# MoE experts with more than 128 tokens: the selection-mark tile is shared between the two-block path and its nested overflow blocks

A Trainium2 kernel in Tile, reviewed for correctness before it was run.

## The reference

~~~python
import math
import jax, jax.numpy as jnp
from jax import lax
import numpy as np
D_MODEL = 1024
BATCH = 1
SEQ = 256
DEPTH = 2
N_MIXERS = 2
BLOCK_Q = 128
DA_HEADS = 8
DA_HEAD_DIM = 64
SB_HEADS = 16
SB_HEAD_DIM = 64
REL_BUCKETS = 32
REL_MAX_DIST = 128
MOE_GROUPS = 4
MOE_EXPERTS_PER_GROUP = 8
MOE_TOP_K = 2
MOE_HIDDEN = 512
N_EXPERTS = MOE_GROUPS * MOE_EXPERTS_PER_GROUP
DEEPNORM_ALPHA = (2 * DEPTH) ** 0.25
DEEPNORM_BETA = (8 * DEPTH) ** -0.25
LN_EPS = 1e-5
RMS_EPS = 1e-6
NEG_INF = -1e30
N_DA_LAYERS = (DEPTH + 1) // 2
N_SB_LAYERS = DEPTH // 2
kernel_name = "hybrid_diffattn_stickbreak_hmoe_deepnorm"
def layer_norm(x, g, b):
    xf = x.astype(jnp.float32)
    mu = jnp.mean(xf, axis=-1, keepdims=True)
    xc = xf - mu
    var = jnp.mean(xc * xc, axis=-1, keepdims=True)
    return (xc * lax.rsqrt(var + LN_EPS) * g.astype(jnp.float32) + b.astype(jnp.float32)).astype(x.dtype)
def rel_bucket(q_pos, k_pos):
    n = jnp.maximum(q_pos[:, None] - k_pos[None, :], 0)
    max_exact = REL_BUCKETS // 2
    nf = jnp.maximum(n, 1).astype(jnp.float32)
    large = max_exact + (jnp.log(nf / max_exact) / math.log(REL_MAX_DIST / max_exact)
                         * (REL_BUCKETS - max_exact)).astype(jnp.int32)
    large = jnp.minimum(large, REL_BUCKETS - 1)
    return jnp.where(n < max_exact, n, large)
def diff_attention(x, wq, wk, wv, wo, lq1, lk1, lq2, lk2, subln_g, rel_table, layer_idx):
    b, s, _ = x.shape
    q = (x @ wq).reshape(b, s, DA_HEADS, 2, DA_HEAD_DIM)
    k = (x @ wk).reshape(b, s, DA_HEADS, 2, DA_HEAD_DIM)
    v = (x @ wv).reshape(b, s, DA_HEADS, 2 * DA_HEAD_DIM)
    lam_init = 0.8 - 0.6 * math.exp(-0.3 * layer_idx)
    f32 = jnp.float32
    lam = (jnp.exp(jnp.sum(lq1.astype(f32) * lk1.astype(f32)))
           - jnp.exp(jnp.sum(lq2.astype(f32) * lk2.astype(f32))) + lam_init)
    k_pos = jnp.arange(s)
    scale = DA_HEAD_DIM ** -0.5
    g = subln_g.astype(f32)
    def block(i):
        start = i * BLOCK_Q
        qb = lax.dynamic_slice_in_dim(q, start, BLOCK_Q, axis=1)
        q_pos = start + jnp.arange(BLOCK_Q)
        bias = jnp.transpose(rel_table[rel_bucket(q_pos, k_pos)], (2, 0, 1)).astype(f32)
        logits = jnp.einsum('bqhcd,bkhcd->bhcqk', qb, k).astype(f32) * scale + bias[None, :, None]
        causal = k_pos[None, :] <= q_pos[:, None]
        logits = jnp.where(causal, logits, NEG_INF)
        p = jax.nn.softmax(logits, axis=-1)
        attn = p[:, :, 0] - lam * p[:, :, 1]
        o = jnp.einsum('bhqk,bkhe->bqhe', attn.astype(x.dtype), v).astype(f32)
        o = o * lax.rsqrt(jnp.mean(o * o, axis=-1, keepdims=True) + RMS_EPS) * g
        return (o * (1.0 - lam_init)).astype(x.dtype)
    blocks = lax.map(block, jnp.arange(s // BLOCK_Q))
    o = jnp.moveaxis(blocks, 0, 1).reshape(b, s, DA_HEADS * 2 * DA_HEAD_DIM)
    return o @ wo
def stick_breaking(x, wq, wk, wv, wo):
    b, s, _ = x.shape
    q = (x @ wq).reshape(b, s, SB_HEADS, SB_HEAD_DIM)
    k = (x @ wk).reshape(b, s, SB_HEADS, SB_HEAD_DIM)
    v = (x @ wv).reshape(b, s, SB_HEADS, SB_HEAD_DIM)
    k_pos = jnp.arange(s)
    scale = SB_HEAD_DIM ** -0.5
    def block(i):
        start = i * BLOCK_Q
        qb = lax.dynamic_slice_in_dim(q, start, BLOCK_Q, axis=1)
        q_pos = start + jnp.arange(BLOCK_Q)
        z = jnp.einsum('bqhd,bkhd->bhqk', qb, k).astype(jnp.float32) * scale
        strict = k_pos[None, :] < q_pos[:, None]
        log_fail = jnp.where(strict, jax.nn.log_sigmoid(-z), 0.0)
        later = lax.cumsum(log_fail, axis=3, reverse=True) - log_fail
        w = jnp.where(strict, jnp.exp(jax.nn.log_sigmoid(z) + later), 0.0)
        return jnp.einsum('bhqk,bkhd->bqhd', w.astype(x.dtype), v)
    blocks = lax.map(block, jnp.arange(s // BLOCK_Q))
    o = jnp.moveaxis(blocks, 0, 1).reshape(b, s, SB_HEADS * SB_HEAD_DIM)
    return o @ wo
def hier_moe(x, w_group, b_group, w_expert, b_expert, w1, w3, w2):
    b, s, d = x.shape
    t = b * s
    f32 = jnp.float32
    xt = x.reshape(t, d)
    g_prob = jax.nn.softmax((xt @ w_group + b_group).astype(f32), axis=-1)
    g_gate, g_idx = lax.top_k(g_prob, 1)
    e_logits = (xt @ w_expert + b_expert).astype(f32).reshape(t, MOE_GROUPS, MOE_EXPERTS_PER_GROUP)
    e_logits = jnp.take_along_axis(e_logits, g_idx[:, :, None], axis=1)[:, 0]
    e_prob = jax.nn.softmax(e_logits, axis=-1)
    e_gate, e_idx = lax.top_k(e_prob, MOE_TOP_K)
    e_gate = e_gate / jnp.sum(e_gate, axis=-1, keepdims=True)
    weight = g_gate * e_gate
    expert_id = g_idx * MOE_EXPERTS_PER_GROUP + e_idx
    gates = jnp.sum(jax.nn.one_hot(expert_id, N_EXPERTS, dtype=f32) * weight[..., None], axis=1)
    def step(acc, ew):
        w1e, w3e, w2e, ge = ew
        h = jax.nn.silu(xt @ w1e) * (xt @ w3e)
        return acc + ge[:, None] * (h @ w2e).astype(f32), None
    y, _ = lax.scan(step, jnp.zeros((t, d), f32), (w1, w3, w2, gates.T))
    return y.astype(x.dtype).reshape(b, s, d)
def setup_inputs(seed: int = 0) -> dict:
    key = jax.random.key(seed)
    ks = jax.random.split(key, 26)
    nrm = jax.random.normal
    D = D_MODEL
    da_qk = DA_HEADS * 2 * DA_HEAD_DIM
    da_v = DA_HEADS * 2 * DA_HEAD_DIM
    sb_w = SB_HEADS * SB_HEAD_DIM
    inv = D ** -0.5
    return {
        "x": nrm(ks[0], (BATCH, SEQ, D), jnp.float32),
        "rel_table": 0.5 * nrm(ks[1], (REL_BUCKETS, DA_HEADS), jnp.float32),
        "da_wq": inv * nrm(ks[2], (N_DA_LAYERS, D, da_qk), jnp.float32),
        "da_wk": inv * nrm(ks[3], (N_DA_LAYERS, D, da_qk), jnp.float32),
        "da_wv": DEEPNORM_BETA * inv * nrm(ks[4], (N_DA_LAYERS, D, da_v), jnp.float32),
        "da_wo": DEEPNORM_BETA * da_v ** -0.5 * nrm(ks[5], (N_DA_LAYERS, da_v, D), jnp.float32),
        "da_lq1": 0.1 * nrm(ks[6], (N_DA_LAYERS, DA_HEAD_DIM), jnp.float32),
        "da_lk1": 0.1 * nrm(ks[7], (N_DA_LAYERS, DA_HEAD_DIM), jnp.float32),
        "da_lq2": 0.1 * nrm(ks[8], (N_DA_LAYERS, DA_HEAD_DIM), jnp.float32),
        "da_lk2": 0.1 * nrm(ks[9], (N_DA_LAYERS, DA_HEAD_DIM), jnp.float32),
        "da_subln_g": 1.0 + 0.02 * nrm(ks[10], (N_DA_LAYERS, 2 * DA_HEAD_DIM), jnp.float32),
        "sb_wq": inv * nrm(ks[11], (N_SB_LAYERS, D, sb_w), jnp.float32),
        "sb_wk": inv * nrm(ks[12], (N_SB_LAYERS, D, sb_w), jnp.float32),
        "sb_wv": DEEPNORM_BETA * inv * nrm(ks[13], (N_SB_LAYERS, D, sb_w), jnp.float32),
        "sb_wo": DEEPNORM_BETA * sb_w ** -0.5 * nrm(ks[14], (N_SB_LAYERS, sb_w, D), jnp.float32),
        "ln_mix_g": 1.0 + 0.02 * nrm(ks[15], (DEPTH, D), jnp.float32),
        "ln_mix_b": 0.02 * nrm(ks[16], (DEPTH, D), jnp.float32),
        "ln_ffn_g": 1.0 + 0.02 * nrm(ks[17], (DEPTH, D), jnp.float32),
        "ln_ffn_b": 0.02 * nrm(ks[18], (DEPTH, D), jnp.float32),
        "moe_w_group": inv * nrm(ks[19], (DEPTH, D, MOE_GROUPS), jnp.float32),
        "moe_b_group": 0.01 * nrm(ks[20], (DEPTH, MOE_GROUPS), jnp.float32),
        "moe_w_expert": inv * nrm(ks[21], (DEPTH, D, N_EXPERTS), jnp.float32),
        "moe_b_expert": 0.01 * nrm(ks[22], (DEPTH, N_EXPERTS), jnp.float32),
        "moe_w1": inv * nrm(ks[23], (DEPTH, N_EXPERTS, D, MOE_HIDDEN), jnp.float32),
        "moe_w3": inv * nrm(ks[24], (DEPTH, N_EXPERTS, D, MOE_HIDDEN), jnp.float32),
        "moe_w2": DEEPNORM_BETA * MOE_HIDDEN ** -0.5 * nrm(ks[25], (DEPTH, N_EXPERTS, MOE_HIDDEN, D), jnp.float32),
    }
def reference(x, rel_table, da_wq, da_wk, da_wv, da_wo, da_lq1, da_lk1, da_lq2, da_lk2, da_subln_g,
              sb_wq, sb_wk, sb_wv, sb_wo, ln_mix_g, ln_mix_b, ln_ffn_g, ln_ffn_b,
              moe_w_group, moe_b_group, moe_w_expert, moe_b_expert, moe_w1, moe_w3, moe_w2):
    for layer in range(DEPTH):
        j = layer // N_MIXERS
        if layer % N_MIXERS == 0:
            mix = diff_attention(x, da_wq[j], da_wk[j], da_wv[j], da_wo[j], da_lq1[j], da_lk1[j],
                                 da_lq2[j], da_lk2[j], da_subln_g[j], rel_table, layer)
        else:
            mix = stick_breaking(x, sb_wq[j], sb_wk[j], sb_wv[j], sb_wo[j])
        x = layer_norm(DEEPNORM_ALPHA * x + mix, ln_mix_g[layer], ln_mix_b[layer])
        ffn = hier_moe(x, moe_w_group[layer], moe_b_group[layer], moe_w_expert[layer],
                       moe_b_expert[layer], moe_w1[layer], moe_w3[layer], moe_w2[layer])
        x = layer_norm(DEEPNORM_ALPHA * x + ffn, ln_ffn_g[layer], ln_ffn_b[layer])
    return x
_drawn_inputs = setup_inputs
def setup_inputs(seed=0):
    import zlib
    import numpy as np
    out = dict(_drawn_inputs(seed))
    spreads = {}
    factors = {'da_lq1': 4.922,
     'da_lk2': 7.923,
     'da_subln_g': 5.414,
     'moe_b_group': 21.673,
     'moe_b_expert': 22.063}
    for name, (base, spread) in spreads.items():
        noise = np.random.default_rng([zlib.crc32(name.encode()), seed]).standard_normal(out[name].shape)
        drawn = base * np.exp(spread * noise) if base else spread * noise
        out[name] = __import__('jax').numpy.asarray(drawn.astype(out[name].dtype))
    for name, factor in factors.items():
        out[name] = (out[name] * factor).astype(out[name].dtype)
    return out
~~~

## The kernel before

This version deadlocked:

~~~text
DeadlockException: Deadlock detected!
Tile ohm_2497 (needed by I-2496, BassTileConditionalBlock from kernel.py::894) is waiting for a slot of tag 'ohm' (without tag= or offset=, a tile's tag is its name) of pool 'moe0' (bufs=1); all of that tag's slots are held by ohm_2336.
If the tiles on a line above must be live at the same time, raise bufs= for their tag or give some of them another tag.
  line 1116, in kernel: nc, arrays = _build(inputs)
  line 1111, in _build: with _tile.TileContext(nc) as tc:
~~~

Parts that the change does not touch are left out, as marked.

~~~python
import math
from contextlib import ExitStack
import concourse.bass as bass
import concourse.tile as tile
from concourse import mybir
from concourse._compat import with_exitstack
F32 = mybir.dt.float32
F32R = mybir.dt.float32r
BF = mybir.dt.bfloat16
I32 = mybir.dt.int32
AF = mybir.ActivationFunctionType
OP = mybir.AluOpType
AX = mybir.AxisListType
ET = mybir.EngineType
P = 128
D = 1024
S = 256
NT = S // P
KC = D // P
DEPTH = 2
N_EXP = 32
N_GRP = 4
EPG = 8
HID = 512
BUCKETS = 32
MAX_DIST = 128
ALPHA = (2 * DEPTH) ** 0.25
LAM_INIT = 0.8 - 0.6 * math.exp(0.0)
NEG = -1e30
CAP = 64
GRP = 256 // CAP
VEC = 384
RING = 16
SPLIT = 5
LAST_SPLIT = 27
STAY = ((4, 8, 2, 4), (6, 8, 2, 4))
LATE_SPLIT = 56
PROJ_BANKS = ('ASASAAA', 'ASAAAAA')
WARM_START, WARM_ROUTE, WARM_NORM = 8, 4, 20
@with_exitstack
def trunk(ctx: ExitStack, tc: tile.TileContext, a, out, dbg=None):
    nc = tc.nc
    ctx.enter_context(tc.manual_schedule())
    cp = ctx.enter_context(tc.tile_pool(name="cp", bufs=1))
    pS = ctx.enter_context(tc.tile_pool(name="pS", bufs=2, space=bass.MemoryType.PSUM))
    pA = ctx.enter_context(tc.tile_pool(name="pA", bufs=2, space=bass.MemoryType.PSUM))
    pY = ctx.enter_context(tc.tile_pool(name="pY", bufs=2, space=bass.MemoryType.PSUM))
    dr = ctx.enter_context(tc.tile_pool(name="dr", bufs=1, space=bass.MemoryType.DRAM))
    rg = ctx.enter_context(tc.tile_pool(name="rg", bufs=RING))
    sp = ctx.enter_context(tc.tile_pool(name="sp", bufs=1))
    sm = ctx.enter_context(tc.tile_pool(name="sm", bufs=2))
    wp = ctx.enter_context(tc.tile_pool(name="wp", bufs=1))
    def bankS():
        return pS.tile([P, 2, 512], F32, name="bS")
    def bankA():
        return pA.tile([P, 512], F32, name="bA")
    def bankY():
        return pY.tile([P, 512], F32, name="bY")
    class X:
        @classmethod
        def new(cls):
            cls.x = wp.tile([P, 2048], F32, name="x").rearrange("p (t d) -> p t d", t=NT)
    def blk(i, g, dt=F32):
        return wp.tile([P, 1024], dt, name=f"T{i}").rearrange("p (g n) -> p g n", g=g)
    def load_ring(src, g, w, parts=1):
        t = rg.tile([P, 2048], F32, name="w").rearrange("p (g w) -> p g w", g=g)
        for i in range(0, g, g // parts):
            nc.sync.dma_start(t[:, i:i + g // parts], src[:, i:i + g // parts])
        return lambda i, lo, hi: t[:, i, lo:hi]
    def load_blocks(ids):
        def load(src, g, w):
            n = g // 2
            t = [blk(i, n) for i in ids]
            for i in range(2):
                nc.sync.dma_start(t[i], src[:, i * n:(i + 1) * n])
            return lambda i, lo, hi: t[i // n][:, i % n, lo:hi]
        return load
    def load_rows(src, g, w):
        t = wp.tile([P, 2048], F32, name="x").rearrange("p (g w) -> p g w", g=g)
        nc.sync.dma_start(t, src)
        return lambda i, lo, hi: t[:, i, lo:hi]
    def load_split(tag):
        def load(src, g, w):
            n = w // 512
            t = [sp.tile([P, 512], F32, name=tag, bufs=SPLIT) for _ in range(4)]
# ... lines 86 to 93 left out
    LATE = {(0, 0): "T12", (0, 2): "T38", (0, 3): "T67", (0, 4): "wl", (0, 5): "x", (1, 0): "wh"}
    for layer in range(DEPTH):
# ... lines 96 to 106 left out
        for e in range(N_EXP):
# ... lines 108 to 110 left out
            for j, item in enumerate(((v1[:, 0:4], 4, 512), (v3[:, 0:4], 4, 512), (v1[:, 4:8], 4, 512),
                                      (v3[:, 4:8], 4, 512), (v2[:, 0], 2, 1024), (v2[:, 1], 2, 1024))):
                if e == 0 or (e, j) in LATE:
                    late_items[layer][e, j] = item
                if (e, j) not in LATE:
# ... lines 116 to 120 left out
    def fits(place, key):
        return place == "ring" or key[0] == "moe" and (place == "T12" or key[2] < LAST_SPLIT)
    def refill(names=("ring",), parts=1):
        free.extend(names)
# ... lines 125 to 144 left out
    tab = cp.tile([BUCKETS, 8], F32, name="tab")
    pool0 = ExitStack()
    ph0 = pool0.enter_context(tc.tile_pool(name="at0", bufs=1))
    oneh = ph0.tile([P, VEC], F32, name="aT", bufs=2)[0:BUCKETS]
# ... lines 149 to 156 left out
    zerob = cp.tile([P, P], BF, name="zerob")
# ... lines 158 to 167 left out
    oneb = cp.tile([P, P], BF, name="oneb")
    nc.vector.memset(oneb, 1.0)
    jp = ph0.tile([P, VEC], F32, name="at", bufs=2)[:, 0:P]
    nc.gpsimd.iota(jp, pattern=[[1, P]], base=0, channel_multiplier=-1, allow_small_or_imprecise_dtypes=True)
    ident = cp.tile([P, P], F32, name="ident")
    nc.vector.tensor_scalar(ident, jp, 0.0, None, op0=OP.is_equal)
    identb = cp.tile([P, P], BF, name="identb")
    nc.vector.tensor_scalar(identb, jp, 0.0, None, op0=OP.is_equal)
    upb = cp.tile([P, P], BF, name="upb")
    nc.vector.tensor_scalar(upb, jp, 0.0, None, op0=OP.is_gt)
    tri = cp.tile([P, P], F32R, name="tri")
    nc.vector.tensor_scalar(tri, jp, 0.0, -1.0, op0=OP.is_le, op1=OP.mult)
    ones = cp.tile([P, P], F32R, name="ones")
    nc.vector.tensor_scalar(ones, jp, 0.0, -1.0, op0=OP.mult, op1=OP.add)
    negone = ones.bitcast(F32)
    maskb = cp.tile([P, P], BF, name="maskb")
    nc.vector.tensor_scalar(maskb, jp, 0.0, NEG, op0=OP.is_le, op1=OP.mult)
    scaled = cp.tile([P, P], F32, name="scaled")
    nc.vector.tensor_scalar(scaled, ident, ALPHA, None, op0=OP.mult)
    io = cp.tile([P, 256], F32, name="io")
    nc.gpsimd.iota(io, pattern=[[1, 256]], base=1, channel_multiplier=0, allow_small_or_imprecise_dtypes=True)
    order = cp.tile([P, N_EXP], F32, name="order")
    nc.gpsimd.iota(order, pattern=[[-1, N_EXP]], base=N_EXP, channel_multiplier=0, allow_small_or_imprecise_dtypes=True)
    mhalf = cp.tile([P, 16], F32, name="mhalf")
    nc.vector.memset(mhalf, -0.5)
    wr = cp.tile([P, KC, 36], F32, name="wr")
    rb = cp.tile([P, 36], F32, name="rb")
    gcs = [cp.tile([P, 2, KC], F32, name=f"gc{i}") for i in range(DEPTH)]
    gps = [cp.tile([P, 2, KC], F32, name=f"gp{i}") for i in range(DEPTH)]
    fold = cp.tile([P, 36], F32, name="fold")
# ... lines 198 to 224 left out
    def ln_tiles():
        return [sm.tile([P, 2, 6], F32, name=f"st{t}") for t in range(NT)]
    def ln_scale(st, t):
        mv = sm.tile([P, 2], F32, name="mv")
        rs = sm.tile([P, 1], F32, name="rs")
# ... lines 230 to 248 left out
    def split_next(hold, engines=None):
# ... lines 250 to 256 left out
        wh = sp.tile([P, 512], F32R, name="wh", bufs=SPLIT)
        wl = sp.tile([P, 512], F32R, name="wl", bufs=SPLIT)
        split(wh, wl, hold["w"](k, 0, 512),
              *(engines or hold["engines"][n % 2 + (2 if n >= LATE_SPLIT else 0)]))
        if k == 3:
            refill()
# ... lines 263 to 267 left out
    def attention(layer, ph, ln_ffn):
        xh = sp.tile([P, KC, S], F32R, name="xh")
        xl = sp.tile([P, KC, S], F32R, name="xl")
        nc.scalar.preload_act_table_set("natural_log_exp_and_others")
        def put_x(t, k, ps):
            split(xh[:, k:k + 4, t * P:(t + 1) * P], xl[:, k:k + 4, t * P:(t + 1) * P], ps)
        oh, ol = {}, {}
        if ln_ffn:
            ln_ffn, hold = ln_ffn
        else:
            hold = new_hold(0)
        def put_o(c, ps, scale=None):
            i = c // 4
            if c % 4 == 0:
                oh[i] = sp.tile([P, 4, S], F32R, name="xh") if i else blk(6, 4, F32R)
                ol[i] = sp.tile([P, 4, S], F32R, name="xl") if i else blk(7, 4, F32R)
            dh, dl = oh[i][:, c % 4, :], ol[i][:, c % 4, :]
            if scale is None:
                split(dh, dl, ps)
# ... lines 287 to 297 left out
        def proj_N(ps, sh, sl, k, c, wh, wl, ts=range(NT)):
            for t in ts:
# ... lines 300 to 302 left out
                nc.tensor.matmul(ps[t], sl[:, c, tok], wh, start=False, stop=k == KC - 1)
        run = (diff_heads if layer == 0 else stick_heads)(ph, put_o)
        side = run.plan
        if layer:
# ... lines 307 to 331 left out
        for u in range(32):
# ... lines 333 to 368 left out
            else:
# ... lines 370 to 378 left out
                for kk in range(2):
                    split_next(hold)
                    c = 2 * q + kk
                    if u < 30:
                        proj_N(acc[h], oh[i], ol[i], 4 * i + c, c, *hold["ready"].pop(0))
                    if kk == 0:
                        middle(u)
# ... lines 386 to 401 left out
        def finish_wo(t, cs):
            for c in cs:
                proj_N(acc[1], oh[1], ol[1], 4 + c, c, *hold["ready"][c], ts=[t])
        def turn_z(t, i, copy):
            ps = bankS()[:, 0] if PROJ_BANKS[layer][6] == "S" else bankA()
# ... lines 407 to 423 left out
        yh = sp.tile([P, NT, D], F32R, name="xh")
        yl = sp.tile([P, NT, D], F32R, name="xl")
# ... lines 426 to 435 left out
        nb = sm.tile([P, 1], F32, name="nb")
# ... lines 437 to 449 left out
    def diff_heads(ph, put_o):
        R = Heads()
        turns = [0]
        def wide():
            turns[0] += 1
            return blk(8, 1)[:, 0] if turns[0] % 2 else ph.tile([P, 2 * VEC], F32, name="f3")
        lq = ph.tile([P, VEC], F32, name="aT", bufs=2)[:, 0:256].rearrange("p (i n) -> p i n", i=4)
        for i, nm in enumerate(("da_lq1", "da_lk1", "da_lq2", "da_lk2")):
            nc.sync.dma_start(lq[:, i, :], row(a[nm], 64))
        sg = ph.tile([P, 1], F32, name="sg")
        nc.sync.dma_start(sg, a["da_subln_g"].rearrange("o p -> p o"))
        btr = []
        def spread():
            ps = bankY()
            nc.tensor.matmul(ps[0:8, 0:VEC], tab, oneh, start=True, stop=True)
            vec = ph.tile([P, VEC], F32, name="at", bufs=2)[0:8]
            nc.vector.tensor_copy(vec, ps[0:8, 0:VEC])
            nc.vector.memset(vec[:, 0:P - 1], NEG)
            scr = dr.tile([8, VEC], F32, name="scr")
# ... lines 469 to 477 left out
        nlam = ph.tile([P, 1], F32, name="nlam")
        def prepare():
            pr = ph.tile([P, VEC], F32, name="at", bufs=2)[:, 0:128].rearrange("p (i n) -> p i n", i=2)
            nc.vector.tensor_tensor(pr, lq[:, 0:4:2, :], lq[:, 1:4:2, :], op=OP.mult)
            ls = ph.tile([P, 2], F32, name="ls")
# ... lines 483 to 497 left out
        def s1(h):
# ... lines 499 to 506 left out
            mx = sm.tile([P, 2, NT], F32, name="mx")
            ss = sm.tile([P, 2, NT], F32, name="ss")
# ... lines 509 to 521 left out
        def s2(h):
            p, ss = held.pop(h)
            ri = sm.tile([P, 2, NT], F32, name="ri", bufs=6)
            cf = sm.tile([P, NT], F32, name="cf")
            nc.vector.reciprocal(ri, ss)
            nc.vector.scalar_tensor_tensor(cf, ss[:, 0, :], nlam, ri[:, 1, :], op0=OP.mult, op1=OP.mult)
            at = ph.tile([P, VEC], F32, name="at", bufs=2)
# ... lines 529 to 532 left out
        def s3(h):
# ... lines 534 to 537 left out
            aT = ph.tile([P, VEC], F32, name="aT", bufs=2)
# ... lines 539 to 552 left out
        def norm(i):
            ov = R.o[:, :, (i % 2) * 256:(i % 2) * 256 + 256].rearrange("p t (h n) -> p t h n", h=2)
            sq = wide()[:, 0:512].rearrange("p (t h n) -> p t h n", t=NT, h=2)
            ms = sm.tile([P, NT, 2], F32, name="ms")
# ... lines 557 to 583 left out
    def stick_heads(ph, put_o):
        R = Heads()
# ... lines 586 to 611 left out
        def l2(c):
            zs, z, l = held[c]
            nc.vector.scalar_tensor_tensor(l, z, 0.0, l, op0=OP.max, op1=OP.add)
            lh = blk(8, 1, F32R)[:, 0, 0:2 * VEC] if c % 2 else ph.tile([P, 2 * VEC], F32R, name="lh")
            ll = ph.tile([P, 2 * VEC], F32R, name="ll", bufs=2)
# ... lines 617 to 653 left out
    def sml(n, nm, dt=F32):
        return sp.tile([P, NT, n], dt, name=nm)
# ... lines 656 to 691 left out
    def moe(layer, ph, norm):
        (lg, mk, gm, m1, m2, h1, h2), xh, xl = norm
        gc = gps[layer]
        acc = []
        for t in range(NT):
            b2 = bankS()
            acc.append([b2[:, 0], b2[:, 1]])
        for i in range(WARM_ROUTE):
            for t in range(NT):
                for h in range(2):
                    zero(acc[t][h])
        ps = bankY()
        nc.tensor.matmul(ps[:, 0:32], upb, mk[:, 0, :], start=True, stop=True)
        nc.tensor.matmul(ps[:, 32:64], oneb, mk[:, 0, :], start=True, stop=False)
        nc.tensor.matmul(ps[:, 32:64], upb, mk[:, 1, :], start=False, stop=True)
        nc.tensor.matmul(ps[:, 64:96], oneb, mk[:, 0, :], start=True, stop=False)
        nc.tensor.matmul(ps[:, 64:96], oneb, mk[:, 1, :], start=False, stop=True)
        pos = sml(N_EXP, "pos")
        nc.vector.scalar_tensor_tensor(pos, ps[:, 0:64].rearrange("p (t e) -> p t e", t=NT), 1.0, mk,
                                       op0=OP.add, op1=OP.mult)
        counts = ps[0:1, 64:96]
        gate = sml(N_EXP, "gate")
        def finish_gates():
            ge = sml(4, "ge")
            nc.vector.tensor_tensor(ge, lg[:, :, 0:4], gm.to_broadcast([P, NT, 4]), op=OP.subtract)
            ex = sml(1, "ex")
            nc.vector.tensor_tensor(ex, m2, m1, op=OP.subtract)
            nc.scalar.activation(ge, ge, AF.Exp)
            nc.scalar.activation(ex, ex, AF.Exp)
            nc.scalar.preload_act_table_set("silu_and_others")
            gs = sml(1, "gs")
            nc.vector.reduce_sum(gs, ge, axis=AX.X)
            den = sml(1, "den")
            nc.vector.scalar_tensor_tensor(den, ex, 1.0, gs, op0=OP.add, op1=OP.mult)
            w1 = sml(1, "w1")
            nc.vector.reciprocal(w1, den)
            w2 = sml(1, "w2")
            nc.vector.tensor_tensor(w2, ex, w1, op=OP.mult)
            nc.vector.tensor_tensor(h1, mk, h2, op=OP.subtract)
            for t in range(NT):
                nc.vector.tensor_scalar(gate[:, t], h1[:, t], w1[:, t], None, op0=OP.mult)
            for t in range(NT):
                nc.vector.scalar_tensor_tensor(gate[:, t], h2[:, t], w2[:, t], gate[:, t], op0=OP.mult, op1=OP.add)
        def group_marks(g):
            oh = ph.tile([P, NT, GRP, CAP], F32R, name="oh")
            for t in range(NT):
                nc.vector.tensor_tensor(oh[:, t], io[:, None, 0:CAP].to_broadcast([P, GRP, CAP]),
                                        pos[:, t, g * GRP:(g + 1) * GRP, None].to_broadcast([P, GRP, CAP]),
                                        op=OP.is_equal)
            return oh
        def gather(oh):
            xg = [blk(i, 4) for i in (4, 5)]
            def step(i, bank=bankA):
                k = 2 * i
                ps = bank()
                for kk in range(2):
                    c = slice((k + kk) * P, (k + kk + 1) * P)
                    n = 0
                    for t in range(NT):
                        for part in (xh, xl):
                            nc.tensor.matmul(ps[:, kk * 256:kk * 256 + 256], part[:, t, c],
                                             oh[:, t].rearrange("p e c -> p (e c)"), start=n == 0, stop=n == 3)
                            n += 1
                for kk in range(2):
                    sv, g, b = ps[:, kk * 256:kk * 256 + 256], gc[:, 0, k + kk:k + kk + 1], gc[:, 1, k + kk:k + kk + 1]
                    if i % 2:
                        nc.scalar.activation(xg[(k + kk) // 4][:, (k + kk) % 4, :], sv, AF.Identity, scale=g, bias=b)
                    else:
                        nc.vector.tensor_scalar(xg[(k + kk) // 4][:, (k + kk) % 4, :], sv, g, b, op0=OP.mult, op1=OP.add)
            return xg, step
        def combine(gT, gs, yh, yl, last=False):
            for t in range(NT):
                for y in (yh, yl):
                    for h in range(2):
                        r = slice(h * 64, h * 64 + 64)
                        nc.tensor.matmul(acc[t][h], gT[r, t * P:(t + 1) * P], y[r, :], start=False,
                                         stop=last and y is yl, skip_group_check=True, tile_position=(h * 64, 0))
        def marks(e, b0, C, tag):
            gg = ph.tile([P, NT, P // C, C], F32, name="gg" + tag)
            for t in range(NT):
                nc.vector.tensor_scalar(gg[:, t], io[:, None, b0:b0 + C].to_broadcast([P, P // C, C]),
                                        pos[:, t, e:e + 1], None, op0=OP.is_equal)
            return gg.rearrange("p t a b -> p t (a b)")
        def gates(e, gg, gT, gs, bank):
            ps = bank()
            for t in range(NT):
                nc.tensor.transpose(ps[:, t * P:(t + 1) * P], gg[:, t], ident)
            for t in range(NT):
                nc.tensor.matmul(ps[:, S:S + 1], gg[:, t], gate[:, t, e:e + 1], start=t == 0, stop=t == NT - 1)
            nc.scalar.copy(gT, ps[:, 0:S])
            nc.scalar.copy(gs, ps[:, S:S + 1])
        def outputs(e, tag):
            n = 1 if tag else 2
            y = blk(3 if tag else 6 + e % 2, 2, F32R)
            return (ph.tile([P, S], F32R, name="gT" + tag, bufs=n), ph.tile([P, 1], F32, name="gv" + tag, bufs=n),
                    y[:, 0], y[:, 1])
        def stay(i, e):
            if e + 1 == N_EXP:
                hum(STAY[layer][i])
        def hum(n):
            for i in range(n):
                nc.tensor.matmul(acc[i % NT][i // NT % 2], zerob, zerob[:, None, :].to_broadcast([P, 4, P]),
                                 start=False, stop=False, skip_group_check=True)
        def up(e, C, xs, w1, w3, ps, tag, first=None):
            nt = P // C
            W = 2 * HID // nt
            if first is not None:
                first(0)
            for k in range(KC):
                if k in (0, 4) and not tag:
                    stay(k // 4, e)
                if first is not None and k % 2 == 0:
                    first(k // 2 + 1)
                for j in range(nt):
                    w = (w1, w3)[2 * j // nt][k // 4]
                    j2 = j % (nt // 2)
                    nc.tensor.matmul(ps[j * C:(j + 1) * C, 0:W], xs(k), w(k % 4, j2 * W, (j2 + 1) * W),
                                     start=k == 0, stop=k == KC - 1, skip_group_check=True, tile_position=(0, j * C))
        def take_up(u, ps, W):
            ud = u[:, 0:W].rearrange("x (q c p) -> x q c p", c=2, p=P)
            us = ps[:, 0:W].rearrange("x (q p c) -> x q p c", c=2, p=P)
            nc.vector.tensor_copy(ud[:, :, 0], us[:, :, :, 0])
            nc.scalar.copy(ud[:, :, 1], us[:, :, :, 1])
        def turn_up(u, ps, W):
            for c in range(W // P):
                nc.tensor.transpose(ps[:, c * P:(c + 1) * P], u[:, c * P:(c + 1) * P], ident)
        def glu(ps, U, W):
            pv = ps[:, 0:W].rearrange("p (c n) -> p c n", n=P)
            s, hT = (U[:, i:i + W // 2].rearrange("p (c n) -> p c n", n=64) for i in (0, 256))
            nc.scalar.activation(s, pv[:, :, 0:64], AF.Silu)
            nc.vector.tensor_tensor(hT, s, pv[:, :, 64:P], op=OP.mult)
            return hT
        def down(C, hT, w2, ps):
            nt = P // C
            W = 2 * HID // nt
            for c in range(W // P):
                for j in range(nt):
                    h, q = divmod(j, nt // 2)
                    m = q * 2 + c
                    nc.tensor.matmul(ps[j * C:(j + 1) * C, :], hT[:, c, q * C:(q + 1) * C],
                                     w2[m // 2](m % 2, h * 512, (h + 1) * 512), start=c == 0, stop=c == W // P - 1,
                                     skip_group_check=True, tile_position=(0, j * C))
        def store(out, ps):
            gT, gs, yh, yl = out
            nc.scalar.activation(yh, ps, AF.Copy, scale=gs)
            nc.vector.scalar_tensor_tensor(yl, ps, gs, yh.bitcast(F32), op0=OP.mult, op1=OP.subtract)
        def expert(e, b0, C, xs, w1, w3, w2, tag, out, fill=None, between=None, first=None, U=None):
            bank = bankY if tag else bankA
            W = 2 * HID * C // P
            gg = marks(e, b0, C, tag)
            ps = bank()
            up(e, C, xs, w1, w3, ps, tag, first)
            if between is not None:
                between()
            if U is None:
                U = blk(8, 1)[:, 0]
            take_up(U[:, 0:HID], ps, W)
            onward(e, C, gg, U, bank, w2, tag, out, fill)
        def onward(e, C, gg, U, bank, w2, tag, out, fill):
            W = 2 * HID * C // P
            gates(e, gg, out[0], out[1], bank)
            ps = bank()
            turn_up(U[:, 0:HID], ps, W)
            if fill is not None:
                fill()
            if not tag:
                stay(2, e)
            hT = glu(ps, U[:, HID:], W)
            ps = bankY()
            down(C, hT, w2, ps)
            store(out, ps)
        def big(e, n, xs, w1, w3, w2, out, fill):
            gg = marks(e, 0, CAP, "")
            oh = over_marks(e, io[:, CAP:2 * CAP], CAP, "m")
            pa = bankA()
            up(e, CAP, xs, w1, w3, pa, "")
            U = blk(8, 1)[:, 0]
            take_up(U[:, 0:HID], pa, HID)
            with tc.If(n > CAP, label=f"o{layer}_{e}") as both:
                foresee("s", e + 1)
                ggm = marks(e, CAP, CAP, "m")
                xm = gather_over(oh, CAP)
                gates(e, gg, out[0], out[1], bankA)
                pt = bankA()
                turn_up(U[:, 0:HID], pt, HID)
                pb = bankY()
                up(e, CAP, lambda k: xm[:, k, :], w1, w3, pb, "m")
                hT = glu(pt, U[:, 0:HID], HID)
                outm = outputs(e, "m")
                take_up(U[:, HID:], pb, HID)
                gates(e, ggm, outm[0], outm[1], bankY)
                pt = bankY()
                turn_up(U[:, HID:], pt, HID)
                ya = bankY()
                down(CAP, hT, w2, ya)
                hT = glu(pt, U[:, HID:], HID)
                store(out, ya)
                yb = bankY()
                down(CAP, hT, w2, yb)
                store(outm, yb)
                fill()
                combine(*outm)
                with tc.If(n > 2 * CAP):
                    more(e, 2 * CAP, w1, w3, w2, U=U)
                    with tc.If(n > 3 * CAP):
                        more(e, 3 * CAP, w1, w3, w2, U=U)
            with both.Else():
                foresee("s", e + 1)
                onward(e, CAP, gg, U, bankA, w2, "", out, fill)
        def over_marks(e, ids, n, tag):
            oh = ph.tile([P, NT, n], F32R, name="oh" + tag)
            for t in range(NT):
                nc.vector.tensor_scalar(oh[:, t], ids, pos[:, t, e:e + 1], None, op0=OP.is_equal)
            return oh
        def gather_over(oh, n):
            xg = blk(3, 2)[:, 0].rearrange("p (k n) -> p k n", k=KC)
            g = min(KC, 512 // n)
            for k in range(0, KC, g):
                ps = bankY()
                for kk in range(g):
                    parts = [(v, t) for v in (xh, xl) for t in range(NT)]
                    for i, (v, t) in enumerate(parts):
                        nc.tensor.matmul(ps[:, kk * n:(kk + 1) * n], v[:, t, (k + kk) * P:(k + kk + 1) * P],
                                         oh[:, t], start=i == 0, stop=i == len(parts) - 1)
                for kk in range(g):
                    sv, ga, be = ps[:, kk * n:(kk + 1) * n], gc[:, 0, k + kk:k + kk + 1], gc[:, 1, k + kk:k + kk + 1]
                    if kk % 2:
                        nc.scalar.activation(xg[:, k + kk, :], sv, AF.Identity, scale=ga, bias=be)
                    else:
                        nc.vector.tensor_scalar(xg[:, k + kk, :], sv, ga, be, op0=OP.mult, op1=OP.add)
            return xg
        def more(e, b0, w1, w3, w2, U=None):
            xg = gather_over(over_marks(e, io[:, b0:b0 + CAP], CAP, "m"), CAP)
            out = outputs(e, "m")
            expert(e, b0, CAP, lambda k: xg[:, k, :], w1, w3, w2, "m", out, U=U)
            combine(*out)
        cnt = sp.tile([1, N_EXP], I32, name="cnt")
        nc.vector.tensor_copy(cnt, counts)
        xg, step0 = gather(group_marks(0))
        def first(i):
            if i < 4:
                step0(i, bankY)
            else:
                finish_gates()
        def norm_rows(pre, tag, tags):
            rows = sp.tile([P, 512], F32, name=tag, bufs=SPLIT)
            tiles = [[], []]
            for i in range(2):
                nc.sync.dma_start(rows[64 * i:64 * i + 33:32, :],
                                    a[pre + "gb"[i]][layer].rearrange("(h n) -> h n", h=2))
            for i in range(2):
                for h in range(2):
                    r = rows[64 * i + 32 * h:64 * i + 32 * h + 1, :]
                    g = sp.tile([P, 512], F32, name=tags[i], bufs=SPLIT)
                    nc.gpsimd.partition_broadcast(g, r, channels=P)
                    tiles[i].append(g)
            return tiles
        def finish_x():
            gt = norm_rows("ln_mix_", "wh", ("wh", "wh"))
            X.new()
            for t in range(NT):
                for h in range(2):
                    c = slice(h * 512, (h + 1) * 512)
                    v = X.x[:, t, c]
                    q = slice(h * 64, (h + 1) * 64)
                    nc.gpsimd.tensor_tensor(turned(v), chunks(xh[:, t, :].bitcast(F32))[:, :, q],
                                            chunks(xl[:, t, :].bitcast(F32))[:, :, q], op=OP.add)
                    for i in range(2):
                        nc.gpsimd.tensor_tensor(v, v, gt[i][h], op=(OP.mult, OP.add)[i])
            if dbg:
                dbg(f"mix{layer}", X.x)
        def count(e):
            engines = [ET.PE, ET.Activation, ET.DVE] + ([] if e else [ET.SP])
            return nc.values_load(cnt[0:1, e:e + 1], engines=engines, min_val=0, max_val=S)
        def again(j):
            src = late_items[layer][0, j][0]
            def w(i, lo, hi):
                t = ph.tile([P, 512], F32, name="wm")
                nc.scalar.dma_start(t, src[:, i, lo:hi])
                return t
            return w
        def overflow(e, n, w1, w3, w2):
            if e == 0:
                w1, w3, w2 = [(again(j), again(k)) for j, k in ((0, 2), (1, 3), (4, 5))]
            with tc.If(n > CAP, label=f"o{layer}_{e}"):
                more(e, CAP, w1, w3, w2)
                with tc.If(n > 2 * CAP):
                    more(e, 2 * CAP, w1, w3, w2)
                    with tc.If(n > 3 * CAP):
                        more(e, 3 * CAP, w1, w3, w2)
        def start_sums():
            for t in range(NT):
                for h in range(2):
                    nc.tensor.matmul(acc[t][h], scaled, X.x[:, t, h * 512:(h + 1) * 512], start=False, stop=False,
                                     skip_group_check=True)
        def foresee(kind, e):
            if e < N_EXP:
                tc.mark_branch_hint_location(f"{kind}{layer}_{e}", ns[e] > (32 if kind == "s" else CAP), engines=[ET.PE])
        done = None
        hold = new_hold(1)
        ns = {0: count(0)}
        for e in range(N_EXP):
            w = take_moe(layer, e)
            w1, w3, w2 = (w[0], w[2]), (w[1], w[3]), (w[4], w[5])
            c0 = (e % GRP) * CAP
            n = ns[e]
            if e + 1 < N_EXP:
                ns[e + 1] = count(e + 1)
            res = outputs(e, "")
            if e % GRP == GRP - 1 and e + 1 < N_EXP:
                oh_next = group_marks((e + 1) // GRP)
            def fill():
                if done is not None:
                    combine(*done)
            def run(C, **kw):
                expert(e, 0, C, lambda k: xg[k // 4][:, k % 4, c0:c0 + C], w1, w3, w2, "", res, fill, **kw)
            def between():
                overflow(e, n, w1, w3, w2)
                foresee("s", e + 1)
            if e == 0:
                foresee("o", e)
                run(CAP, between=between, first=first)
            else:
                with tc.If(n > 32, label=f"s{layer}_{e}") as cmp:
                    foresee("o", e)
                    big(e, n, lambda k: xg[k // 4][:, k % 4, c0:c0 + CAP], w1, w3, w2, res, fill)
                with cmp.Else():
                    foresee("s", e + 1)
                    run(32)
            free_now = [p for p in freed(layer, e) if p in ("ring", "T12", "wl", "wh", "x")]
            if e == 0 and layer + 1 < DEPTH:
                load_layer(layer + 1)
            if e == 29:
                start_sums()
            if e + 2 == LAST_SPLIT:
                finish_x()
                gt = norm_rows("ln_ffn_", "wl", ("wh", "wl"))
            refill(free_now)
            if e % GRP == GRP - 1 and e + 1 < N_EXP:
                xg, step = gather(oh_next)
                for i in range(4):
                    step(i)
            done = res
        if layer + 1 < DEPTH:
            split_next(hold, (nc.scalar.copy, nc.gpsimd))
        stay(3, N_EXP - 1)
        combine(*done, last=True)
        if layer + 1 < DEPTH:
            warm(WARM_NORM)
        st = ln_tiles()
        sc = []
        def last():
            for t in range(NT):
                for h in range(2):
                    ln_stats(st, t, h, acc[t][h])
                    if t and h == 0:
                        nb = sm.tile([P, 1], F32, name="nb")
                        nc.vector.scalar_tensor_tensor(nb, sc[0][0][:, 0:1], -1.0, sc[0][1], op0=OP.mult, op1=OP.mult)
                sc.append(ln_scale(st, t))
            z = {(t, h): blk((3, 4, 5, 8)[2 * t + h], 2)[:, 0] for t in range(NT) for h in range(2)}
            mv, rs = sc[0]
            for h in range(2):
                nc.scalar.activation(z[0, h], acc[0][h], AF.Identity, scale=rs, bias=nb)
            for i in range(2):
                nc.gpsimd.tensor_tensor(z[0, 0], z[0, 0], gt[i][0], op=(OP.mult, OP.add)[i])
            for i in range(2):
                nc.vector.tensor_tensor(z[0, 1], z[0, 1], gt[i][1], op=(OP.mult, OP.add)[i])
            mv, rs = sc[1]
            for h in range(2):
                nc.vector.scalar_tensor_tensor(z[1, h], acc[1][h], mv[:, 0:1], gt[0][h], op0=OP.subtract, op1=OP.mult)
                nc.vector.scalar_tensor_tensor(z[1, h], z[1, h], rs, gt[1][h], op0=OP.mult, op1=OP.add)
            for t, h in ((0, 1), (0, 0), (1, 0), (1, 1)):
                nc.sync.dma_start(ov[:, t, h * 512:(h + 1) * 512], z[t, h])
        if layer + 1 < DEPTH:
            for t in range(NT):
                for h in range(2):
                    ln_stats(st, t, h, acc[t][h])
                sc.append(ln_scale(st, t))
        def finish(h):
            for t in range(NT):
                nc.vector.scalar_tensor_tensor(halves(t)[h], acc[t][h], sc[t][0][:, 0:1], gt[0][h], op0=OP.subtract,
                                               op1=OP.mult)
            for t in range(NT):
                nc.vector.scalar_tensor_tensor(halves(t)[h], halves(t)[h], sc[t][1], gt[1][h], op0=OP.mult, op1=OP.add)
        return (finish, hold) if layer + 1 < DEPTH else last
    ov = out[0].rearrange("(t p) d -> p t d", p=P)
    for layer in range(DEPTH):
        if layer == 0:
            with pool0:
                norm = attention(layer, ph0, None)
        else:
            with tc.tile_pool(name=f"at{layer}", bufs=1) as ph:
                norm = attention(layer, ph, finish)
        with tc.tile_pool(name=f"moe{layer}", bufs=1) as ph:
            finish = moe(layer, ph, norm)
    finish()
_INS = ["x", "rel_table", "da_wq", "da_wk", "da_wv", "da_wo", "da_lq1", "da_lk1", "da_lq2", "da_lk2", "da_subln_g",
        "sb_wq", "sb_wk", "sb_wv", "sb_wo", "ln_mix_g", "ln_mix_b", "ln_ffn_g", "ln_ffn_b",
        "moe_w_group", "moe_b_group", "moe_w_expert", "moe_b_expert", "moe_w1", "moe_w3", "moe_w2"]
def _buckets():
    import numpy as np
    n = np.maximum(np.arange(VEC) - (P - 1), 0)
    exact = BUCKETS // 2
    big = exact + (np.log(np.maximum(n, 1).astype(np.float32) / exact) / math.log(MAX_DIST / exact)
                   * (BUCKETS - exact)).astype(np.int32)
    b = np.where(n < exact, n, np.minimum(big, BUCKETS - 1))
    return (np.arange(BUCKETS)[:, None] == b[None, :]).astype(np.float32)
def _build(inputs, dbg_make=None):
    import numpy as _np
    import concourse.bacc as _bacc
    import concourse.tile as _tile
    from concourse import mybir as _mybir
    nc = _bacc.Bacc("TRN2", target_bir_lowering=False, num_devices=1, dynamic_dma_scratch_size=1024)
    arrays, args = {}, {}
    for name in _INS + ["c_bucket"]:
        a = _buckets() if name == "c_bucket" else _np.ascontiguousarray(inputs[name])
        arrays[f"in_{name}_dram"] = a
        args[name] = nc.dram_tensor(f"in_{name}_dram", a.shape, _mybir.dt.from_np(a.dtype), kind="ExternalInput").ap()
    out = nc.dram_tensor("out_0_dram", (1, S, D), F32, kind="ExternalOutput").ap()
    with _tile.TileContext(nc) as tc:
        trunk(tc, args, out, dbg_make(nc) if dbg_make else None)
    return nc, arrays
def kernel(**inputs):
    from concourse.bass_utils import run_bass_kernel_spmd as _run
    nc, arrays = _build(inputs)
    r = _run(nc, [arrays], core_ids=[0])
    return r.results[0]["out_0_dram"]
~~~

## The change

An expert with more than 64 tokens handles its first two 64-token blocks together in `big`, and any third or fourth block in nested conditionals through `more`. The change passes the selection-mark tile that `big` already holds down to `more` and `over_marks`. The later blocks then rewrite that tile instead of asking the one-slot tag `ohm` for another. Expert 0, which reaches `more` through `overflow`, still allocates its own tile.

~~~diff
--- before.py
+++ after.py
@@ -891,16 +891,16 @@
                 store(outm, yb)
                 fill()
                 combine(*outm)
                 with tc.If(n > 2 * CAP):
-                    more(e, 2 * CAP, w1, w3, w2, U=U)
+                    more(e, 2 * CAP, w1, w3, w2, U, oh)
                     with tc.If(n > 3 * CAP):
-                        more(e, 3 * CAP, w1, w3, w2, U=U)
+                        more(e, 3 * CAP, w1, w3, w2, U, oh)
             with both.Else():
                 foresee("s", e + 1)
                 onward(e, CAP, gg, U, bankA, w2, "", out, fill)
-        def over_marks(e, ids, n, tag):
-            oh = ph.tile([P, NT, n], F32R, name="oh" + tag)
+        def over_marks(e, ids, n, tag, oh=None):
+            oh = oh or ph.tile([P, NT, n], F32R, name="oh" + tag)
             for t in range(NT):
                 nc.vector.tensor_scalar(oh[:, t], ids, pos[:, t, e:e + 1], None, op0=OP.is_equal)
             return oh
         def gather_over(oh, n):
@@ -919,10 +919,10 @@
                         nc.scalar.activation(xg[:, k + kk, :], sv, AF.Identity, scale=ga, bias=be)
                     else:
                         nc.vector.tensor_scalar(xg[:, k + kk, :], sv, ga, be, op0=OP.mult, op1=OP.add)
             return xg
-        def more(e, b0, w1, w3, w2, U=None):
-            xg = gather_over(over_marks(e, io[:, b0:b0 + CAP], CAP, "m"), CAP)
+        def more(e, b0, w1, w3, w2, U=None, oh=None):
+            xg = gather_over(over_marks(e, io[:, b0:b0 + CAP], CAP, "m", oh), CAP)
             out = outputs(e, "m")
             expert(e, b0, CAP, lambda k: xg[:, k, :], w1, w3, w2, "m", out, U=U)
             combine(*out)
         cnt = sp.tile([1, N_EXP], I32, name="cnt")
~~~

## The check

The check is the build for the chip, then a run in the instruction-level simulator with its race detector on. The run must end, and the outputs must be finite and agree with the reference within bounds. The ways it can end:

A. it passes
B. a data race: two accesses to the same memory (SBUF, PSUM or DRAM) that nothing orders, a PSUM bank conflict among them
C. a semaphore race: a wait that different increments can meet, or an increment or clear that is not ordered with a wait and can change what the wait sees
D. deadlock or hang: instructions wait on each other for ever, whether the build finds the cycle, the simulator stops, or the run times out
E. NaN or inf turns up in an output or on the way
F. wrong values: finite, but they differ from the reference by more than the check allows
G. a read of memory that was never written or still holds another tile's data, or an access out of bounds
H. the build refuses the kernel: no space, an operand or instruction that the hardware rules do not allow, or a check of the builder such as low-precision accumulation
I. the chip stops the program with an error

## The review, before the run

**The reported cycle.** `big` creates `oh = over_marks(e, io[:, CAP:2 * CAP], CAP, "m")` before `with tc.If(n > CAP, ...) as both`. Its reader, `xm = gather_over(oh, CAP)`, is inside that If, so the slot comes back only after the whole conditional. The nested `If(n > 2 * CAP)` then asked for a second `ohm` with bufs=1. Now `more(e, 2 * CAP, w1, w3, w2, U, oh)` reaches `oh = oh or ph.tile(...)` and no second tile is made. The positional order matches `more(e, b0, w1, w3, w2, U=None, oh=None)`. `overflow` passes neither argument and allocates as before.

**Other one-slot tags in the nested block.** This is where a second deadlock would sit.
- `T8`: `U` is also held across the If, but it is handed down, so `if U is None` does not allocate.
- `T3`: `xm` is made inside the If and last read by `up(..., pb, "m")`. The `y` of `outm` takes the slot next and is last read by `combine(*outm)`, ahead of the nested If. The slot is free for the `xg` of `more`.
- `ggm`, `gTm`, `gvm`: all made inside the If and finished by `combine(*outm)`.
- `bY` (2 slots): the most live at once is `pt` plus `ya`, or `hT`'s source plus one output bank. All are drained by `store(outm, yb)`.
- `bA` (2 slots): `pa` is finished by `take_up` before the If. `gates` and `pt` use two in either branch.

Expert 0 has the same sequence, `more` followed by nested `more`. The build got past it to line 894, so release inside a conditional works for these tags. The fourth block repeats the third with the same `U` and `oh`.

**Reuse of `oh` in flight.** PE reads it in `gather_over`; DVE rewrites it in the nested block. It is one tracked tile, so the write after read and the following read after write both get waits. Nothing after the nested blocks needs the old marks: `ggm` is a separate tile and `xm` is already gathered. The next expert's `ohm` waits for the release after `both`.

**`U` regions.** `turn_up` reads columns 0:512 before `glu(pt, U[:, 0:HID], HID)` overwrites them. The second block uses 512:1024. The first `hT` occupies 256:512 and is read by `down` before any nested `take_up` rewrites it.

**Shapes and indices.** `oh` is [128, 2, 64] F32R for every block. `io` has 256 columns holding 1..256, and the last slice is 192:256. `pos` is one-based, with zero for unselected tokens, so the `is_equal` marks are right. With C=64, W is 512 and four chunks go through `down`. Empty slots have gate zero and add nothing.

**PSUM flags.** `gather_over` closes each 64-column group before the next `start`. The Trainium skill's "PSUM — Partial Sum Buffer" page says such a start clears written bits, not data, so finished groups survive. The two row halves in `up` and `down` lie in different quadrants.

**Results across branches.** `out` is first written inside either branch. `gT` and `gv` have two slots and `y` alternates `T6` and `T7`. `fill()` runs once in each branch, so `done` is combined exactly once.

**Space.** No new tag and no larger tile is introduced.

**Least trust.** `oh or ph.tile(...)` tests the truth of a tile object where neighbouring code uses `is None`. An object without a special truth method counts as true. If it counted as false, the old deadlock would return; if the test raised, the build would stop. The other open point is the rest of `big`, including its `both.Else()`, which the earlier build had not finished scheduling. `onward` there uses `gg`, `U`, `out`, two `bA` slots and one `bY` slot, all available.

**Numerics.** The arithmetic is unchanged for up to 128 tokens, and the rewritten marks hold the same values a fresh tile would.

A 0.77, B 0.03, C 0.02, D 0.08, E 0.01, F 0.03, G 0.02, H 0.03, I 0.01

Forecast: A

## The result

The version passed the check. It also gave the right result on a Trainium2 chip.

## Why

**The old cycle.** In code order the holder comes first. `big` makes its mark tile with `oh = over_marks(e, io[:, CAP:2 * CAP], CAP, "m")`, before `with tc.If(n > CAP, ...) as both`. That tile's reader, `xm = gather_over(oh, CAP)`, is inside the If.

The waiter comes later. `with tc.If(n > 2 * CAP)`, inside the same If, called `more`, and `over_marks` there asked for a second `ohm`. The message names the conditional block at line 894 as the one in need. By the hunk numbering, line 894 is this nested If.

So the nested block waited for the only `ohm` slot. The held tile had been made outside the If that contains both its reader and the waiter. The reading that fits is that its release falls after that whole If, which cannot end before the nested block.

**Why the change removes it.** `more(e, 2 * CAP, w1, w3, w2, U, oh)` hands the held tile to `over_marks`. There `oh = oh or ph.tile(...)` keeps it, so nothing in the nested blocks asks for `ohm`. The fourth block gets the same `U` and `oh`. The two versions differ only in this, and the build now completes.

It also shows that a tile object counts as true in `oh or ...`. A false value would have brought the second request back.

**Rewriting the shared tile.** PE reads the old marks in the gather for `xm`, and DVE later writes the new ones. Tile tracks both as accesses to one tile.

The data gives a second order. `take_up(U[:, HID:], pb, HID)` has DVE read the product of `up(..., pb, "m")`, whose matmuls follow the gather's on PE. The Trainium skill's "TensorE: Matmul & The Clock Gate" page says matmuls complete in program order. DVE therefore passes this point only after the gather has read the marks.

Nothing reads the old marks after that. `ggm` is a tile of its own, and `xm` is already gathered.

**The other one-slot tags.**
- `T8` is held across the If as `U`, but `U` is passed on, so `if U is None` makes no new tile.
- `T3` is made inside the If as `xm`, then as the `y` of `outputs(e, "m")`. Its last reader, `combine(*outm)`, comes before the nested block.
- `ggm`, `gTm` and `gvm` are also made inside the If and have their last use by `combine(*outm)`.

**Numbers.** Every `over_marks` call makes marks of shape [128, 2, 64], so the shared tile fits. All 64 columns are rewritten for both token tiles before the next gather. The last ids are `io[:, 192:256]`, within the 256 columns of `io`.

**Slips that would have broken it (not run).** Leaving `oh` off the fourth block's call would make that block ask for an `ohm` while `big` still holds the slot. Leaving off `U` would do the same on `T8`. A gather from the first marks placed after the nested blocks would select the wrong tokens whenever a nested block had run.

**What is not settled.** Nothing shown says how many tokens each expert received. The average is 256 · 2 / 32 = 16, so blocks past 128 tokens may never have run, in the simulator or on the chip. The build result covers their slots. Their values and waits rest on reading the code. The message does not print when the slot would have been released.

## On a chip

The chip run gave the right result, but like the simulator run it says nothing of the shared tile's rewrite for a third block unless some expert after expert 0 drew more than 128 tokens, nor of the rewrite for a fourth unless one drew more than 192, and no token counts are shown. This rests on the conditions in the code, `n > 2 * CAP` and `n > 3 * CAP`.

## The review in hindsight

The forecast was right. The deciding step was to place the reader of `oh` inside the If and its allocation outside, and then to ask the same question of each other one-slot tag: "`U` is also held across the If, but it is handed down". That was the likeliest place for a second deadlock, and the review closed it from the code.

The doubt about `oh or ph.tile(...)` was fairly weighed; the build settled it.

One inference left a step unstated: "The build got past it to line 894, so release inside a conditional works for these tags." The message names one waiter and one holder and does not list what had already been scheduled. The missing step is that tiles of one tag are first written in code order. Expert 0's `ohm` tiles come earlier, so they had to give the slot back before the tile of `big` could hold it. The passing build supports the claim.

The review also never asked whether any expert exceeds 128 tokens in the check. A passing run might therefore not exercise the rewritten marks at all.

## What to carry to other kernels

When a one-slot tile is allocated before a conditional and read inside it, check every nested block for another request of the same tag, and make the same check for each other tag held across the conditional. Handing the held tile down to every nested call removes the request; then check that every reader of the old contents comes before the rewrite and that a wait orders the two. A completed build covers the slots of all branches; a correct output covers only the branches that the data takes.
